# A change to a kernel

A Trainium2 kernel in raw Bass. Each change is traced through the code before it is run; then its result is given, and at the end why.

## The inputs

From the reference program:

~~~python
D_MODEL = 1024
BATCH = 1
SEQ = 512
DEPTH = 1
CHUNK = 64
N_META = 16
HEAD_DIM = 64
N_Q_HEADS = 8
N_KV_HEADS = 2
Q_PER_KV = N_Q_HEADS // N_KV_HEADS
ATTN_WIDTH = N_Q_HEADS * HEAD_DIM
KV_WIDTH = N_KV_HEADS * HEAD_DIM
WINDOW = 128
WINDOW_CHUNKS = WINDOW // CHUNK
LRU_WIDTH = D_MODEL // 2
LRU_BLOCKS = 8
LRU_BLOCK = LRU_WIDTH // LRU_BLOCKS
CONV_WIDTH = 4
LRU_C = 8.0
MIX_WIDTH = ATTN_WIDTH + LRU_WIDTH
IN_WIDTH = ATTN_WIDTH + 2 * KV_WIDTH + 2 * LRU_WIDTH
D_FF = 2816
EPS = 1e-6
ATTN_SCALE = HEAD_DIM ** -0.5
NEG_INF = -1e30
kernel_name = "hymba_rglru_swa_sink_macaron"
_drawn_inputs = setup_inputs
def setup_inputs(seed: int = 0) -> dict:
    key = jax.random.key(seed)
    ks = jax.random.split(key, 26)
    f32 = jnp.float32
    def nrm(k, shape, scale):
        return jax.random.normal(k, shape, f32) * scale
    def gain(k, shape):
        return 1.0 + 0.05 * jax.random.normal(k, shape, f32)
    a0 = jax.random.uniform(ks[14], (DEPTH, LRU_WIDTH), f32, minval=0.9, maxval=0.999)
    sig = a0 ** (1.0 / LRU_C)
    lru_lambda = jnp.log(sig) - jnp.log1p(-sig)
    return {
        "x": nrm(ks[0], (BATCH, SEQ, D_MODEL), 1.0),
        "meta_tokens": nrm(ks[1], (N_META, D_MODEL), 1.0),
        "ffn1_norm": gain(ks[2], (DEPTH, D_MODEL)),
        "ffn1_w_gate": nrm(ks[3], (DEPTH, D_MODEL, D_FF), D_MODEL ** -0.5),
        "ffn1_w_up": nrm(ks[4], (DEPTH, D_MODEL, D_FF), D_MODEL ** -0.5),
        "ffn1_w_down": nrm(ks[5], (DEPTH, D_FF, D_MODEL), D_FF ** -0.5),
        "mix_norm": gain(ks[6], (DEPTH, D_MODEL)),
        "w_in": nrm(ks[7], (DEPTH, D_MODEL, IN_WIDTH), D_MODEL ** -0.5),
        "attn_sinks": nrm(ks[8], (DEPTH, N_Q_HEADS), 1.0),
        "conv_w": nrm(ks[9], (DEPTH, CONV_WIDTH, LRU_WIDTH), CONV_WIDTH ** -0.5),
        "conv_b": nrm(ks[10], (DEPTH, LRU_WIDTH), 0.02),
        "lru_wa": nrm(ks[11], (DEPTH, LRU_BLOCKS, LRU_BLOCK, LRU_BLOCK), LRU_BLOCK ** -0.5),
        "lru_ba": nrm(ks[12], (DEPTH, LRU_BLOCKS, LRU_BLOCK), 0.02),
        "lru_wx": nrm(ks[13], (DEPTH, LRU_BLOCKS, LRU_BLOCK, LRU_BLOCK), LRU_BLOCK ** -0.5),
        "lru_bx": nrm(ks[15], (DEPTH, LRU_BLOCKS, LRU_BLOCK), 0.02),
        "lru_lambda": lru_lambda,
        "attn_out_norm": gain(ks[16], (DEPTH, ATTN_WIDTH)),
        "lru_out_norm": gain(ks[17], (DEPTH, LRU_WIDTH)),
        "w_out": nrm(ks[18], (DEPTH, MIX_WIDTH, D_MODEL), MIX_WIDTH ** -0.5),
        "ffn2_norm": gain(ks[19], (DEPTH, D_MODEL)),
        "ffn2_w_gate": nrm(ks[20], (DEPTH, D_MODEL, D_FF), D_MODEL ** -0.5),
        "ffn2_w_up": nrm(ks[21], (DEPTH, D_MODEL, D_FF), D_MODEL ** -0.5),
        "ffn2_w_down": nrm(ks[22], (DEPTH, D_FF, D_MODEL), D_FF ** -0.5),
        "final_norm": gain(ks[23], (D_MODEL,)),
    }
def setup_inputs(seed=0):
    import zlib
    import numpy as np
    out = dict(_drawn_inputs(seed))
    spreads = {}
    factors = {'attn_sinks': 8.0, 'lru_ba': 8.0, 'lru_bx': 8.0, 'ffn2_norm': 3.917}
    for name, (base, spread) in spreads.items():
        noise = np.random.default_rng([zlib.crc32(name.encode()), seed]).standard_normal(out[name].shape)
        drawn = base * np.exp(spread * noise) if base else spread * noise
        out[name] = __import__('jax').numpy.asarray(drawn.astype(out[name].dtype))
    for name, factor in factors.items():
        out[name] = (out[name] * factor).astype(out[name].dtype)
    return out
~~~

## The kernel

This version passes the check below. Parts that the changes do not touch are left out, as marked.

~~~python
import math
from contextlib import ExitStack
import concourse.bass as bass
from concourse import mybir
F32 = mybir.dt.float32
F32R = mybir.dt.float32r
ALU = mybir.AluOpType
ACT = mybir.ActivationFunctionType
AX_X = mybir.AxisListType.X
P = 128
D_MODEL, SEQ, N_META, D_FF = 1024, 512, 16, 2816
CHUNK, HEAD_DIM, LRU_WIDTH, CONV_WIDTH = 64, 64, 512, 4
EPS, LRU_C = 1e-6, 8.0
ATTN_SCALE = HEAD_DIM ** -0.5
L = N_META + SEQ
KD = D_MODEL // P
J = D_FF // P
HJ = J // 2
NB = LRU_WIDTH // P
NC = SEQ // CHUNK
KEYS = N_META + 2 * CHUNK
ATTN_WIDTH = NB * P
SLOTS, RAW = 4, 2
HALF = KD // 2 * P
U_GU = (0, 82)
U_DOWN = (44, 126)
U_IN, U_OUT = 60, 74
O_QUERY, O_X, O_GATE, O_BRANCH, O_OUT = 2, 6, 10, 18, 22
TURNS = 2 * J // SLOTS
READS_MIX = TURNS + KD // 2
OUT_PAIRS = (0, 1, 3)
READS_OUT = (READS_MIX + O_OUT // 2, READS_MIX + O_OUT // 2, TURNS, TURNS)
READS_FFN2 = tuple(READS_OUT[q] + (len(range(OUT_PAIRS.index(q), 2 * NB, 3)) if q in OUT_PAIRS else 0)
                   for q in range(4))
ALL = [(0, 0, L // 2), (1, L // 2, L // 2)]
REAL = [(0, N_META, SEQ)]
VEC = {}
_at = 0
for _name, _n in (("ffn1", KD), ("mix", KD), ("ffn2", KD), ("final", KD), ("attn", NB), ("lru", NB),
                  ("conv_w", CONV_WIDTH * NB), ("conv_b", NB), ("ba", NB), ("bx", NB), ("lam", NB), ("sink", NB)):
    VEC[_name] = _at
    _at += _n
NVEC = _at
def keys(c):
    return KEYS if c else KEYS - CHUNK
def build_layer(nc, x_t, ffn1_gu, ffn1_down, w_in, w_out, ffn2_gu, ffn2_down, gate_w, vecs, out_t):
    with ExitStack() as ctx:
        def sb(name, shape, dt=F32, where=ctx):
            return where.enter_context(nc.sbuf_tensor(name, shape, dt))
        def sem(name):
            return ctx.enter_context(nc.semaphore(name))
# ... lines 52 to 57 left out
        rstd = sb("rstd", [P, L])
        square = sb("square", [P, L])
        sum_sq = sb("sum_sq", [P, L])
        ones = sb("ones", [P, P])
        vec = sb("vec", [P, NVEC])
        eps = sb("eps", [P, 1])
# ... lines 64 to 81 left out
        y_scaled = sb("y_scaled", [P, 2, SEQ])
        with ExitStack() as early:
            gelu = sb("gelu", [P, NB, SEQ], F32, early)
        yl_tail = sb("yl_tail", [P, NB, SEQ], F32R)
        yl_head = sb("yl_head", [P, NB, SEQ], F32R)
        v_win = sb("v_win", [P, NC, P])
        v_meta = sb("v_meta", [N_META, P])
        prob = sb("prob", [P, NB, KEYS])
        y_attn = sb("y_attn", [P, NB, SEQ])
        x_pad = sb("x_pad", [P, CONV_WIDTH - 1 + L])
        xc = sb("xc", [P, NB, L])
        r_a = sb("r_a", [P, NB, L])
        i_u = sb("i_u", [P, NB, L])
        a_sq = sb("a_sq", [P, L])
        gate_bd = sb("gate_bd", [P, 2, NB, P])
        ident = sb("ident", [P, P])
        small = sb("small", [P, 16, NB])
        rstd_attn = one_m_a2[:, 0, 0:SEQ]
        ps = [ctx.enter_context(nc.psum_tensor(f"ps{i}", [P, 2, 512], F32)) for i in range(4)]
        ps_c, ps_d = ps[2], ps[3]
        x_landed = [sem(f"x_landed{k}") for k in range(KD)]
        vec_landed, bd_landed = sem("vec_landed"), sem("bd_landed")
        w_landed = [sem(f"w_landed{r}") for r in range(RAW)]
        half_landed, half_head, half_tail = sem("half_landed"), sem("half_head"), sem("half_tail")
        head_made, tail_made = sem("head_made"), sem("tail_made")
        units_done = sem("units_done")
        pair_read = [sem(f"pair_read{q}") for q in range(4)]
        const_made, mixer_const = sem("const_made"), sem("mixer_const")
        h_ready, xg_head_made, xg_tail_made = sem("h_ready"), sem("xg_head_made"), sem("xg_tail_made")
        sum_zero, square_made, sum_made = sem("sum_zero"), sem("square_made"), sem("sum_made")
        norm_summed, rms_made, rstd_made = sem("norm_summed"), sem("rms_made"), sem("rstd_made")
# ... lines 113 to 117 left out
        k_windows, v_turned, v_kept = sem("k_windows"), sem("v_turned"), sem("v_kept")
        scores_made, bias_made = sem("scores_made"), sem("bias_made")
        exp_made, prob_made = sem("exp_made"), sem("prob_made")
        p_turned, p_kept, pm_kept = sem("p_turned"), sem("p_kept"), sem("pm_kept")
        pv_made, ya_kept, ya_squared = sem("pv_made"), sem("ya_kept"), sem("ya_squared")
        conv_made, ri_summed, ix_made = sem("conv_made"), sem("ri_summed"), sem("ix_made")
        a_made, om_made, root_made, u_made = sem("a_made"), sem("om_made"), sem("root_made"), sem("u_made")
        gelu_made = sem("gelu_made")
        yl_made, yl_squared = sem("yl_made"), sem("yl_squared")
        ya_head_made, ya_tail_made = sem("ya_head_made"), sem("ya_tail_made")
        yl_head_made, yl_tail_made = sem("yl_head_made"), sem("yl_tail_made")
        h_attn = sem("h_attn")
        out_made, stored = sem("out_made"), sem("stored")
        def unit_tiles(n):
            return HJ if (U_DOWN[0] <= n < U_IN or n >= U_DOWN[1]) else KD
        def col(name, i):
            return vec[:, VEC[name] + i:VEC[name] + i + 1]
        def plus(n, i, per):
            return n if i is None else i * per + n
        def block_of(t, k, i=None, per=0, cols=slice(0, L)):
            if i is None:
                return t[:, k, cols]
            return t[:, bass.ds(i * per + k, 1), cols].rearrange("p a n -> p (a n)")
        def by_piece(ap, pieces):
            return ap.rearrange("p (a n) -> p a n", a=len(pieces))
        def banks(pr, pieces):
            return pr[:, 0:len(pieces), 0:pieces[0][2]]
        def span(pieces):
            return slice(pieces[0][1], L)
        def gu_place(f, u):
            q = (0, 1, 3, 2)[u % SLOTS]
            return q, (0, READS_FFN2[q])[f] + u // SLOTS
        def down_place(f, m):
            return m % 2, (0, READS_FFN2[m % 2])[f] + TURNS + m // 2
        def mix_place(o):
            return o % 2, READS_MIX + o // 2
        def out_place(u):
            q = OUT_PAIRS[u % 3]
            return q, READS_OUT[q] + u // 3
        def wait_read(eng, place, i=None, more=1):
            q, before = place
            if before + more > 0:
                eng.wait_ge(pair_read[q], plus(before + more, i, 1))
        SUM_FFN1, SUM_MIX, SUM_ATTN, SUM_LRU, SUM_FFN2, SUM_FINAL = range(1, 7)
        block = ctx.enter_context(nc.Block())
        @block.sync
        def _(sp):
            def load(n, src, i=None):
                if n >= RAW:
                    sp.wait_ge(head_made, plus(n - RAW + 1, i, SLOTS))
                    sp.wait_ge(tail_made, plus(n - RAW + 1, i, SLOTS))
                if n == RAW:
                    sp.wait_ge(half_head, 1)
                    sp.wait_ge(half_tail, 1)
                sp.dma_start(w_raw[:, n % RAW, 0:unit_tiles(n) * P], src).then_inc(w_landed[n % RAW], 16)
            def sweep(first, u, turns, dram):
                with sp.Fori(0, turns) as i:
                    for s in range(SLOTS):
                        load(first + s, dram[bass.ds(i * SLOTS + (u + s), 1), :, :].rearrange("a p n -> (a p) n"), i)
            sp.dma_start(vec[:, :], vecs).then_inc(vec_landed, 16)
            sp.dma_start(h[:, 0, :], x_t[0, :, :]).then_inc(x_landed[0], 16)
            sp.dma_start(w_raw[:, 0, 0:HALF], ffn1_gu[0, :, 0:HALF]).then_inc(half_landed, 16)
            sp.dma_start(w_raw[:, 0, HALF:KD * P], ffn1_gu[0, :, HALF:KD * P]).then_inc(w_landed[0], 16)
            for k in range(1, KD):
                sp.dma_start(h[:, k, :], x_t[k, :, :]).then_inc(x_landed[k], 16)
            for u in range(1, SLOTS):
                load(u, ffn1_gu[u, :, :])
            sweep(SLOTS, SLOTS, 2 * J // SLOTS - 1, ffn1_gu)
            sweep(U_DOWN[0], 0, 2 * KD // SLOTS, ffn1_down)
            for u in range(SLOTS):
                load(U_IN + u, w_in[u, :, :])
            sp.wait_ge(mixer_const, 1)
            for half in (slice(0, 64), slice(64, P)):
                for g in range(2):
                    sp.dma_start(gate_bd[half, g, :, half], gate_w[half, g, :, :]).then_inc(bd_landed, 16)
            for u in range(SLOTS, U_OUT - U_IN):
                load(U_IN + u, w_in[u, :, :])
            for u in range(U_GU[1] - U_OUT):
                load(U_OUT + u, w_out[u, :, :])
            sweep(U_GU[1], 0, 2 * J // SLOTS, ffn2_gu)
            sweep(U_DOWN[1], 0, 2 * KD // SLOTS, ffn2_down)
            for m in range(KD):
                sp.wait_ge(out_made, m + 1)
                sp.dma_start(out_t[m, :, :], h[:, m, N_META:L]).then_inc(stored, 16)
            sp.wait_ge(stored, 16 * KD)
        @block.tensor
        def _(pe):
            def product(n, pr, tiles, rhs, pieces, i=None, start=True, stop=True, before=None, group=None):
                if n:
                    pe.wait_ge(head_made, plus(n + 1, i, SLOTS))
                    pe.wait_ge(tail_made, plus(n + 1, i, SLOTS))
                s = n % SLOTS
                group = group or tiles
                for t in range(tiles):
                    if n == 0 and t in (0, KD // 2):
                        pe.wait_ge(half_head if t == 0 else head_made, 1)
                        pe.wait_ge(half_tail if t == 0 else tail_made, 1)
                    if before is not None:
                        before(t)
                    head, tail = rhs(t)
                    w_h, w_t = w_head[:, s, t * P:(t + 1) * P], w_tail[:, s, t * P:(t + 1) * P]
                    for p, (w, x) in enumerate(((w_h, head), (w_h, tail), (w_t, head))):
                        for bank, t0, width in pieces:
                            mm = pe.matmul(pr[:, bank + t // group, 0:width], w, x[:, t0:t0 + width],
                                           start=start and p == 0 and t % group == 0,
                                           stop=stop and p == 2 and t % group == group - 1)
                mm.then_inc(units_done, 1)
            def sum_channels(dst, width, ap):
                return pe.matmul(dst[:, 0:width], ones[:, :], ap, start=True, stop=True)
            def norm_sum(v, pieces):
                pe.wait_ge(sum_made, KD * (v + 1) - 1)
                for bank, t0, width in pieces:
                    mm = sum_channels(ps_c[:, bank, :], width, sum_sq[:, t0:t0 + width])
                mm.then_inc(norm_summed, 1)
            def xg(t):
                return xg_head[:, t, :], xg_tail[:, t, :]
            def xg_ready(v):
                def before(t):
                    pe.wait_ge(xg_head_made, KD * v + t + 1)
                    pe.wait_ge(xg_tail_made, KD * v + t + 1)
                return before
            def ffn(f, pieces):
                v = 2 * f
                def sum_within(t):
                    if t == 2:
                        norm_sum(v, pieces)
                def four(u, i=None):
                    first = i is None
                    for s in range(SLOTS):
                        place = gu_place(f, u + s)
                        if first and s == SLOTS - 1:
                            pe.wait_ge(rms_made, SUM_FFN1 if f == 0 else SUM_FFN2)
                        wait_read(pe, place, i, more=0)
                        product(U_GU[f] + u + s, ps[place[0]], KD, xg, pieces, i,
                                before=(xg_ready(v) if s == 0 else sum_within if s == 2 else None) if first else None)
                four(0)
                with pe.Fori(0, TURNS - 1) as i:
                    four(SLOTS, i)
                def hid(part):
                    return lambda t: (hid_head[:, part * HJ + t, :], hid_tail[:, part * HJ + t, :])
                def hid_ready(part):
                    def before(t):
                        if part * HJ + t in (0, J - 1):
                            count = J * f + (J - 1 if part == 0 else J)
                            pe.wait_ge(hid_head_made, count)
                            pe.wait_ge(hid_tail_made, count)
                    return before
                with pe.Fori(0, 2 * KD // SLOTS) as i:
                    for s in range(SLOTS):
                        m, part = s // 2, s % 2
                        if part == 0:
                            wait_read(pe, down_place(f, m), i, more=0)
                        product(U_DOWN[f] + s, ps[m], HJ, hid(part), pieces, i, start=part == 0, stop=part == 1,
                                before=hid_ready(part) if m == 0 else None)
            pe.wait_ge(const_made, 1)
            ffn(0, ALL)
            def project(u, pieces, before=None, o=None):
                place = mix_place(u if o is None else o)
                wait_read(pe, place, more=0)
                product(U_IN + u, ps[place[0]], KD, xg, pieces, before=before)
            project(0, ALL, xg_ready(1))
            norm_sum(1, ALL)
            project(1, ALL)
            project(2, REAL)
            project(3, REAL)
            wait_read(pe, mix_place(1))
            pe.wait_ge(mixer_const, 2)
            for c in range(1, NC):
                t0 = N_META + (c - 1) * CHUNK
                pe.transpose(ps_d[:, c // 4, (c % 4) * P:(c % 4 + 1) * P], v_t[:, t0:t0 + P], ident[:, :])
            pe.transpose(ps_c[0:N_META, 0, 0:P], v_t[:, 0:N_META], ident[:, :]).then_inc(v_turned, 1)
            project(4, REAL)
            def scores(c):
                if c == 0:
# ... lines 292 to 298 left out
                for b in range(NB):
                    for g in range(2):
                        rows = slice(64 * g, 64 * g + 64)
                        mm = pe.matmul(ps_c[rows, b // 2, (b % 2) * KEYS:(b % 2) * KEYS + n],
                                       q_t[rows, b, c * CHUNK:(c + 1) * CHUNK], k_win[rows, w, 0:n],
                                       start=True, stop=True)
                mm.then_inc(scores_made, 1)
            def turn_probs(c):
                pe.wait_ge(prob_made, c + 1)
# ... lines 308 to 313 left out
                for b in range(NB):
                    mm = pe.transpose(ps_d[0:N_META, 1, b * P:(b + 1) * P], prob[:, b, 0:N_META], ident[:, :])
                mm.then_inc(p_turned, 1)
            def values(c):
                pe.wait_ge(p_kept, c + 1)
                pe.wait_ge(pm_kept, c + 1)
                n, w = keys(c) - N_META, max(c, 1)
                for g in range(2):
# ... lines 322 to 326 left out
                    mm = pe.matmul(dst, v_meta[:, rows], pm, start=False, stop=True)
                mm.then_inc(pv_made, 1)
            def lru_gates(b):
                pe.wait_ge(bd_landed, 64)
                pe.wait_ge(conv_made, b + 1)
                for g in range(2):
                    wait_read(pe, mix_place(O_GATE + 2 * b + g), more=0)
                    for bank, t0, width in ALL:
                        mm = pe.matmul(ps[g][:, bank, 0:width], gate_bd[:, g, b, :], xc[:, b, t0:t0 + width],
                                       start=True, stop=True)
                    mm.then_inc(ri_summed, 1)
            for s in range(NC + 2):
                def turn(t):
                    if t == 5 and 1 <= s <= NC:
                        turn_probs(s - 1)
# ... lines 342 to 357 left out
            for u in range(2 * NB):
                attn = u < NB
                head, tail = (ya_head, ya_tail) if attn else (yl_head, yl_tail)
                def before(t):
                    if u % NB == 0:
                        pe.wait_ge(ya_head_made if attn else yl_head_made, t % NB + 1)
                        pe.wait_ge(ya_tail_made if attn else yl_tail_made, t % NB + 1)
                    if u == 0 and t == 2:
                        pe.wait_ge(ya_squared, NC)
                        sum_channels(ps_c[:, 0, :], SEQ, sum_sq[:, N_META:L]).then_inc(norm_summed, 1)
                    if u == 3 and t == 2:
                        pe.wait_ge(yl_squared, 1)
                        sum_channels(ps_c[:, 1, :], SEQ, a_sq[:, 0:SEQ]).then_inc(norm_summed, 1)
                place = out_place(u)
                wait_read(pe, place, more=0)
                product(U_OUT + u, ps[place[0]], KD, lambda t: (head[:, t % NB, :], tail[:, t % NB, :]),
                        [(0, 0, SEQ)], before=before, group=NB)
            ffn(1, REAL)
            norm_sum(3, REAL)
        @block.scalar
        def _(act):
            def split_head(n, i=None):
                cols = unit_tiles(n) * P
                act.wait_ge(w_landed[n % RAW], plus(16 * (n // RAW + 1), i, 16 * SLOTS // RAW))
                if n >= SLOTS:
                    act.wait_ge(units_done, plus(n - SLOTS + 1, i, SLOTS))
                act.activation(w_head[:, n % SLOTS, 0:cols], w_raw[:, n % RAW, 0:cols], ACT.Copy).then_inc(head_made, 1)
            def fetch_table(function):
                act.activation(table_out[:, :], eps[:, 0:1], function)
            def root(which, src, dst, width):
                act.wait_ge(norm_summed, which)
                act.activation(dst, src, ACT.Sqrt, scale=1.0 / width, bias=eps[:, 0:1]).then_inc(rms_made, 1)
            def ffn(f, pieces):
                cols = span(pieces)
                def four(j, n, i=None):
                    for jj in (j, j + 1):
                        wait_read(act, gu_place(f, 2 * jj), i)
                        act.activation(gate_s[:, cols], gate_s[:, cols], ACT.Silu).then_inc(silu_made, 1)
                        split_head(n + 2 * (jj - j), i)
                        act.wait_ge(hid_made, plus(J * f + jj + 1, i, 2))
                        act.activation(block_of(hid_head, jj, i, 2, cols), up_s[:, cols],
                                       ACT.Copy).then_inc(hid_head_made, 1)
                        split_head(n + 2 * (jj - j) + 1, i)
                root(SUM_FFN1 if f == 0 else SUM_FFN2, banks(ps_c, pieces), by_piece(rstd[:, cols], pieces), D_MODEL)
                with act.Fori(0, TURNS - 1) as i:
                    four(0, U_GU[f] + SLOTS, i)
                four(J - 2, U_DOWN[f])
                def down(m, n, i=None):
                    if n is not None:
                        split_head(n, i)
                    if f == 0:
                        wait_read(act, down_place(f, m), i)
                        gain = vec[:, bass.ds(i * 2 + (VEC["mix"] + m), 1)] if i is not None else col("mix", m)
                        act.activation(block_of(xg_head, m, i, 2), block_of(h, m, i, 2), ACT.Copy,
                                       scale=gain).then_inc(xg_head_made, 1)
                    if n is not None:
                        split_head(n + 1, i)
                with act.Fori(0, 2 * KD // SLOTS - 1) as i:
                    for m in range(2):
                        down(m, U_DOWN[f] + SLOTS + 2 * m, i)
                for m in range(2):
                    down(KD - 2 + m, U_IN + 2 * m if f == 0 else None)
# ... lines 420 to 422 left out
            for k in range(KD):
                act.wait_ge(x_landed[k], 16)
                act.activation(xg_head[:, k, :], h[:, k, :], ACT.Copy, scale=col("ffn1", k)).then_inc(xg_head_made, 1)
                if k == 0:
                    act.wait_ge(half_landed, 16)
                    act.activation(w_head[:, 0, 0:HALF], w_raw[:, 0, 0:HALF], ACT.Copy).then_inc(half_head, 1)
                if k == 1:
                    act.wait_ge(w_landed[0], 16)
# ... lines 431 to 462 left out
            def keep_probs(c):
                n = keys(c) - N_META
                act.wait_ge(p_turned, c + 1)
                if c:
                    act.wait_ge(pv_made, c)
                act.activation(p_t[0:n, :], ps_d[0:n, 0, :], ACT.Copy).then_inc(p_kept, 1)
            def gate_sigmoids(b):
                for g, dst in ((0, r_a), (1, i_u)):
                    act.wait_ge(ri_summed, 2 * b + g + 1)
                    act.activation(by_piece(dst[:, b, :], ALL), banks(ps[g], ALL), ACT.Sigmoid,
                                   bias=col(("ba", "bx")[g], b)).then_inc(pair_read[g], 1)
            def decay(b):
                act.wait_ge(lru_consts, 2)
                act.activation(one_m_a2[:, b, :], r_a[:, b, :], ACT.Tanh, scale=small[:, 7, b:b + 1])
                act.activation(r_a[:, b, :], r_a[:, b, :], ACT.Exp, scale=small[:, 6, b:b + 1]).then_inc(act_chain, 1)
                act.wait_ge(act_chain, b + 1)
                if b:
                    act.wait_ge(om_made, b)
                act.activation(a_sq[:, :], r_a[:, b, :], ACT.Square).then_inc(a_made, 1)
            for s in range(NC + 1):
                if s and s != NB + 1:
# ... lines 484 to 498 left out
                if s == 7:
                    for b in range(NB):
                        act.wait_ge(om_made, b + 1)
                        act.activation(one_m_a2[:, b, :], one_m_a2[:, b, :], ACT.Sqrt).then_inc(root_made, 1)
            act.wait_ge(ya_kept, NC)
            for b in range(NB):
                act.activation(ya_head[:, b, :], y_attn[:, b, :], ACT.Copy, scale=col("attn", b)).then_inc(ya_head_made, 1)
            split_head(U_OUT + NB - 1)
            for b in range(NB):
                wait_read(act, mix_place(O_BRANCH + b))
                act.activation(gelu[:, b, :], gelu[:, b, :], ACT.Gelu_apprx_tanh).then_inc(gelu_made, 1)
            act.wait_ge(u_made, 1)
            root(SUM_ATTN, ps_c[:, 0, :], rstd_attn, ATTN_WIDTH)
            for b in range(NB):
                act.wait_ge(yl_made, b + 1)
                act.activation(yl_head[:, b, :], r_a[:, b, 0:SEQ], ACT.Copy, scale=col("lru", b)).then_inc(yl_head_made, 1)
                split_head(U_OUT + NB + b)
                if b == 2:
                    root(SUM_LRU, ps_c[:, 1, :], rstd[:, N_META:L], LRU_WIDTH)
            for u in range(NB):
                split_head(U_GU[1] + u)
                act.wait_ge(h_ready, u + 1)
                for k in (2 * u, 2 * u + 1):
                    act.activation(xg_head[:, k, N_META:L], h[:, k, N_META:L], ACT.Copy,
                                   scale=col("ffn2", k)).then_inc(xg_head_made, 1)
            ffn(1, REAL)
            root(SUM_FINAL, ps_c[:, 0, :], rstd[:, N_META:L], D_MODEL)
        @block.vector
        def _(dve):
            chained = [0]
            def chain(ins):
                chained[0] += 1
                ins.then_inc(dve_chain, 1)
                dve.wait_ge(dve_chain, chained[0])
            def split_tail(n, i=None):
                cols = unit_tiles(n) * P
                dve.wait_ge(head_made, plus(n + 1, i, SLOTS))
                dve.tensor_tensor(w_tail[:, n % SLOTS, 0:cols], w_raw[:, n % RAW, 0:cols],
                                  w_head[:, n % SLOTS, 0:cols].bitcast(F32), ALU.subtract).then_inc(tail_made, 1)
            def tail_of(dst, src, gain, head):
                return dve.scalar_tensor_tensor(out=dst, in0=src, scalar=gain, in1=head.bitcast(F32),
                                                op0=ALU.mult, op1=ALU.subtract)
            def invert(which, ap):
                dve.wait_ge(rms_made, which)
                dve.reciprocal(ap, ap).then_inc(rstd_made, 1)
                dve.wait_ge(rstd_made, which)
            def scaled(place, dst, pieces):
                q = place[0]
                dve.tensor_tensor(by_piece(dst, pieces), banks(ps[q], pieces),
                                  by_piece(rstd[:, span(pieces)], pieces), ALU.mult).then_inc(pair_read[q], 1)
            def ffn(f, pieces):
                cols = span(pieces)
                def four(j, n, i=None):
                    for jj in (j, j + 1):
                        dve.wait_ge(units_done, plus(U_GU[f] + 2 * jj + 1, i, SLOTS))
                        if jj:
                            dve.wait_ge(hid_made, plus(J * f + jj, i, 2))
                        scaled(gu_place(f, 2 * jj), gate_s[:, cols], pieces)
                        split_tail(n + 2 * (jj - j), i)
                        dve.wait_ge(units_done, plus(U_GU[f] + 2 * jj + 2, i, SLOTS))
                        if jj:
                            dve.wait_ge(hid_tail_made, plus(J * f + jj, i, 2))
                        scaled(gu_place(f, 2 * jj + 1), up_s[:, cols], pieces)
                        split_tail(n + 2 * (jj - j) + 1, i)
                invert(SUM_FFN1 if f == 0 else SUM_FFN2, rstd[:, cols])
                four(0, U_GU[f] + SLOTS)
                with dve.Fori(0, TURNS - 2) as i:
                    four(2, U_GU[f] + 2 * SLOTS, i)
                four(J - 2, U_DOWN[f])
                def down(m, n, i=None):
                    if n is not None:
                        split_tail(n, i)
                    dve.wait_ge(units_done, plus(U_DOWN[f] + 2 * m + 2, i, SLOTS))
                    hm = block_of(h, m, i, 2, cols)
                    dve.scalar_tensor_tensor(out=by_piece(hm, pieces), in0=banks(ps[m % 2], pieces), scalar=0.5,
                                             in1=by_piece(hm, pieces), op0=ALU.mult,
                                             op1=ALU.add).then_inc(pair_read[m % 2], 1)
                    if n is not None:
                        split_tail(n + 1, i)
                    if f == 0:
                        wait_read(dve, down_place(f, m), i)
                        dve.wait_ge(xg_head_made, plus(KD + m + 1, i, 2))
                        gain = vec[:, bass.ds(i * 2 + (VEC["mix"] + m), 1)] if i is not None else col("mix", m)
                        tail_of(block_of(xg_tail, m, i, 2), hm, gain, block_of(xg_head, m, i, 2)).then_inc(xg_tail_made, 1)
                with dve.Fori(0, 2 * KD // SLOTS - 1) as i:
                    for m in range(2):
                        down(m, U_DOWN[f] + SLOTS + 2 * m, i)
                for m in range(2):
                    down(KD - 2 + m, U_IN + 2 * m if f == 0 else None)
# ... lines 588 to 606 left out
            def vcols(name):
                return vec[:, VEC[name]:VEC[name] + NB]
# ... lines 609 to 631 left out
            def project(u, dst, pieces, o=None):
                dve.wait_ge(units_done, U_IN + u + 1)
                scaled(mix_place(u if o is None else o), dst, pieces)
# ... lines 635 to 648 left out
            def softmax_bias(c):
                dve.wait_ge(scores_made, c + 1)
                chain(dve.tensor_reduce(small[:, 13, :].rearrange("p (a b) -> p a b", a=2),
                                        ps_c[:, :, 0:2 * KEYS].rearrange("p a (b n) -> p a b n", b=2)[:, :, :, 0:keys(c)],
                                        AX_X, ALU.max))
                chain(dve.scalar_tensor_tensor(out=small[:, 8, :], in0=small[:, 13, :], scalar=-ATTN_SCALE,
                                               in1=small[:, 12, :], op0=ALU.mult, op1=ALU.min))
                dve.tensor_tensor(small[:, 10, :], vcols("sink"), small[:, 8, :], ALU.add).then_inc(bias_made, 1)
            def softmax_scale(c):
                n = keys(c)
                dve.wait_ge(exp_made, c + 1)
                chain(dve.tensor_tensor(small[:, 14, :], small[:, 9, :], small[:, 11, :], ALU.add))
                chain(dve.reciprocal(small[:, 15, :], small[:, 14, :]))
                dve.tensor_tensor(prob[:, :, 0:n], prob[:, :, 0:n],
                                  small[:, 15, :].unsqueeze(2).broadcast_to([P, NB, n]),
                                  ALU.mult).then_inc(prob_made, 1)
            def keep_meta_probs(c):
                dve.wait_ge(p_turned, c + 1)
                if c:
                    dve.wait_ge(pv_made, c)
                dve.tensor_copy(p_t_meta[:, :], ps_d[0:N_META, 1, :]).then_inc(pm_kept, 1)
            def keep_values(c):
                dve.wait_ge(pv_made, c + 1)
                dve.tensor_copy(y_attn[:, :, c * CHUNK:(c + 1) * CHUNK],
                                ps_d[:, 1, 0:NB * CHUNK].rearrange("p (b q) -> p b q", b=NB)).then_inc(ya_kept, 1)
# ... lines 674 to 688 left out
            def one_less_a_squared(b):
                dve.wait_ge(a_made, b + 1)
                dve.scalar_tensor_tensor(out=one_m_a2[:, b, :], in0=a_sq[:, :], scalar=1.0,
                                         in1=one_m_a2[:, b, :], op0=ALU.add, op1=ALU.mult).then_inc(om_made, 1)
            def states(b):
                dve.wait_ge(u_made, b + 1)
                chain(dve.tensor_tensor_scan(xc[:, b, :], r_a[:, b, :], i_u[:, b, :], 0.0, ALU.mult, ALU.add))
            for s in range(NC + 1):
# ... lines 697 to 721 left out
                if s == 8:
                    for b in range(NB):
                        dve.wait_ge(ya_head_made, b + 1)
                        tail_of(ya_tail[:, b, :], y_attn[:, b, :], col("attn", b), ya_head[:, b, :]).then_inc(ya_tail_made, 1)
                if s < NB:
                    if s:
# ... lines 728 to 733 left out
            def out_scaled(u, factor):
                dve.wait_ge(units_done, U_OUT + u + 1)
                place = out_place(u)
                dve.tensor_tensor(y_scaled[:, :, :], ps[place[0]][:, :, :],
                                  factor.unsqueeze(1).broadcast_to([P, 2, SEQ]), ALU.mult).then_inc(pair_read[place[0]], 1)
            def gated(b):
                states(b)
                dve.wait_ge(gelu_made, b + 1)
                dve.tensor_tensor(r_a[:, b, 0:SEQ], gelu[:, b, :], xc[:, b, N_META:L], ALU.mult).then_inc(yl_made, 1)
            for b in range(NB):
                gated(b)
            invert(SUM_ATTN, rstd_attn)
            for b in range(NB):
                dve.wait_ge(yl_head_made, b + 1)
                tail_of(yl_tail[:, b, :], r_a[:, b, 0:SEQ], col("lru", b), yl_head[:, b, :]).then_inc(yl_tail_made, 1)
                if b:
                    dve.wait_ge(h_attn, b)
                out_scaled(b, rstd_attn)
                split_tail(U_OUT + NB + b)
                if b == 2:
                    invert(SUM_LRU, rstd[:, N_META:L])
            dve.wait_ge(h_attn, NB)
            for u in range(NB):
                if u:
                    dve.wait_ge(h_ready, u)
                out_scaled(NB + u, rstd[:, N_META:L])
                wait_read(dve, out_place(NB + u))
                dve.tensor_tensor(h[:, 2 * u:2 * u + 2, N_META:L], h[:, 2 * u:2 * u + 2, N_META:L], y_scaled[:, :, :],
                                  ALU.add).then_inc(h_ready, 1)
                split_tail(U_GU[1] + u)
                dve.wait_ge(h_ready, u + 1)
                for k in (2 * u, 2 * u + 1):
                    dve.wait_ge(xg_head_made, 2 * KD + k + 1)
                    tail_of(xg_tail[:, k, N_META:L], h[:, k, N_META:L], col("ffn2", k),
                            xg_head[:, k, N_META:L]).then_inc(xg_tail_made, 1)
            ffn(1, REAL)
            invert(SUM_FINAL, rstd[:, N_META:L])
            for m in range(KD):
                dve.scalar_tensor_tensor(out=h[:, m, N_META:L], in0=h[:, m, N_META:L], scalar=col("final", m),
                                         in1=rstd[:, N_META:L], op0=ALU.mult, op1=ALU.mult).then_inc(out_made, 1)
        @block.gpsimd
        def _(pool):
            chained = [0]
            def chain(ins):
                chained[0] += 1
                ins.then_inc(pool_chain, 1)
                pool.wait_ge(pool_chain, chained[0])
            def identity():
                chain(pool.memset(ident[:, :], 0.0))
                pool.affine_select(out=ident[:, :], in_=ident[:, :], compare_op=ALU.not_equal, fill=1.0, base=0,
                                   pattern=[[-1, P]], channel_multiplier=1).then_inc(mixer_const, 1)
            def clear_sum(which):
                pool.wait_ge(norm_summed, which - 1)
                pool.memset(sum_sq[:, :], 0.0).then_inc(sum_zero, 1)
                pool.wait_ge(sum_zero, {SUM_MIX: 1, SUM_FFN2: 2, SUM_FINAL: 3}[which])
            def add_square(v, k, cols, i=None):
                hk = block_of(h, k, i, 2, cols)
                pool.tensor_tensor(square[:, cols], hk, hk, ALU.mult).then_inc(square_made, 1)
                pool.wait_ge(square_made, plus(KD * v + k + 1, i, 2))
                pool.tensor_tensor(sum_sq[:, cols], sum_sq[:, cols], square[:, cols], ALU.add).then_inc(sum_made, 1)
                pool.wait_ge(sum_made, plus(KD * v + k, i, 2))
            def ffn(f, pieces):
                cols = span(pieces)
                with pool.Fori(0, J // 2) as i:
                    for j in range(2):
                        pool.wait_ge(silu_made, plus(J * f + j + 1, i, 2))
                        wait_read(pool, gu_place(f, 2 * j + 1), i)
                        pool.tensor_tensor(up_s[:, cols], gate_s[:, cols], up_s[:, cols], ALU.mult).then_inc(hid_made, 1)
                        pool.wait_ge(hid_head_made, plus(J * f + j + 1, i, 2))
                        pool.tensor_tensor(block_of(hid_tail, j, i, 2, cols), up_s[:, cols],
                                           block_of(hid_head, j, i, 2, cols).bitcast(F32),
                                           ALU.subtract).then_inc(hid_tail_made, 1)
                v = 2 * f + 1
                clear_sum(SUM_MIX if f == 0 else SUM_FINAL)
                with pool.Fori(0, KD // 2) as i:
                    for m in range(2):
                        wait_read(pool, down_place(f, m), i)
                        add_square(v, m, cols, i)
            pool.memset(ones[:, :], 1.0)
            pool.memset(eps[:, :], EPS).then_inc(const_made, 1)
            ffn(0, ALL)
            pool.wait_ge(units_done, U_IN)
            pool.memset(gate_bd[:, :, :, :], 0.0).then_inc(mixer_const, 1)
            identity()
            pool.memset(x_pad[:, 0:CONV_WIDTH - 1], 0.0).then_inc(mixer_const, 1)
            pool.wait_ge(norm_summed, SUM_MIX)
            for c in range(NC):
                if c == 5:
                    for b in range(NB):
                        wait_read(pool, mix_place(O_GATE + 2 * b + 1))
                        pool.wait_ge(conv_made, b + 1)
                        pool.tensor_tensor(i_u[:, b, :], i_u[:, b, :], xc[:, b, :], ALU.mult).then_inc(ix_made, 1)
                t0 = c * CHUNK
                pool.wait_ge(ya_kept, c + 1)
                sq = square[:, 0:NB * CHUNK].rearrange("p (b q) -> p b q", b=NB)
                two = square[:, NB * CHUNK:NB * CHUNK + 2 * CHUNK].rearrange("p (b q) -> p b q", b=2)
# ... lines 830 to 834 left out
            for b in range(NB):
                pool.wait_ge(ix_made, b + 1)
                pool.wait_ge(root_made, b + 1)
                pool.tensor_tensor(i_u[:, b, :], i_u[:, b, :], one_m_a2[:, b, :], ALU.mult).then_inc(u_made, 1)
            lru_sum = a_sq[:, 0:SEQ]
            for b in range(NB):
                pool.wait_ge(yl_made, b + 1)
                yb = r_a[:, b, 0:SEQ]
                if b == 0:
# ... lines 844 to 848 left out
                    chain(ins)
                else:
                    ins.then_inc(yl_squared, 1)
            for b in range(NB):
                wait_read(pool, out_place(b))
                pool.tensor_tensor(h[:, 2 * b:2 * b + 2, N_META:L], h[:, 2 * b:2 * b + 2, N_META:L], y_scaled[:, :, :],
                                   ALU.add).then_inc(h_attn, 1)
            clear_sum(SUM_FFN2)
            for k in range(KD):
                pool.wait_ge(h_ready, k // 2 + 1)
                add_square(2, k, slice(N_META, L))
            ffn(1, REAL)
def kernel(x, meta_tokens, ffn1_norm, ffn1_w_gate, ffn1_w_up, ffn1_w_down, mix_norm, w_in, attn_sinks, conv_w, conv_b,
           lru_wa, lru_ba, lru_wx, lru_bx, lru_lambda, attn_out_norm, lru_out_norm, w_out, ffn2_norm, ffn2_w_gate,
           ffn2_w_up, ffn2_w_down, final_norm):
    import numpy as np
    import concourse.bacc as bacc
    from concourse.bass_utils import run_bass_kernel_spmd
    def tiles(w, rows, cols):
        return np.asarray(w).reshape(rows, P, cols, P).transpose(0, 2, 1, 3)
    def units(t):
        return np.ascontiguousarray(t.transpose(0, 2, 1, 3).reshape(t.shape[0], P, t.shape[1] * P))
    def gate_up(gate, up):
        both = np.stack([tiles(gate[0], KD, J), tiles(up[0], KD, J)])
        return units(both.transpose(2, 0, 1, 3, 4).reshape(2 * J, KD, P, P))
    def down(w):
        t = tiles(w[0], J, KD).reshape(2, HJ, KD, P, P)
        return units(t.transpose(2, 0, 1, 3, 4).reshape(2 * KD, HJ, P, P))
    def columns(a):
        return np.asarray(a).reshape(-1, P).T
    heads = np.arange(ATTN_WIDTH).reshape(2, NB, HEAD_DIM).transpose(1, 0, 2).reshape(-1)
    w = np.asarray(w_in[0])
    q, k, v, x_lru, branch = np.split(w, np.cumsum([ATTN_WIDTH, P, P, LRU_WIDTH]), axis=1)
    w_in_units = units(tiles(np.concatenate([k, v, q[:, heads], x_lru, branch], axis=1), KD, U_OUT - U_IN)
                       .transpose(1, 0, 2, 3))
    w = np.asarray(w_out[0])
    w = np.concatenate([w[0:ATTN_WIDTH][heads], w[ATTN_WIDTH:]])
    t = tiles(w, 2 * NB, KD).reshape(2, NB, KD // 2, 2, P, P)
    w_out_units = units(t.transpose(0, 2, 3, 1, 4, 5).reshape(2 * NB, KD, P, P))
    def gates(a):
        return np.asarray(a[0]).reshape(NB, P, 64).transpose(1, 0, 2)
    sinks = np.repeat(np.asarray(attn_sinks[0]).reshape(2, NB), 64, axis=0)
    vecs = np.concatenate([columns(a) for a in (
        ffn1_norm[0], mix_norm[0], ffn2_norm[0], final_norm, attn_out_norm[0][heads], lru_out_norm[0], conv_w[0],
        conv_b[0], lru_ba[0], lru_bx[0], lru_lambda[0])] + [sinks], axis=1)
    tokens = np.concatenate([np.asarray(meta_tokens), np.asarray(x[0])])
    arrays = {
        "x_t": tokens.T.reshape(KD, P, L),
        "ffn1_gu": gate_up(ffn1_w_gate, ffn1_w_up), "ffn1_down": down(ffn1_w_down),
        "w_in": w_in_units, "w_out": w_out_units,
        "ffn2_gu": gate_up(ffn2_w_gate, ffn2_w_up), "ffn2_down": down(ffn2_w_down),
        "gate_w": np.stack([gates(lru_wa), gates(lru_wx)], axis=1),
        "vecs": vecs,
    }
    arrays = {name: np.ascontiguousarray(a) for name, a in arrays.items()}
    nc = bacc.Bacc("TRN2", target_bir_lowering=False, num_devices=1)
    args = {name: nc.dram_tensor(name, a.shape, mybir.dt.from_np(a.dtype), kind="ExternalInput").ap()
            for name, a in arrays.items()}
    args["out_t"] = nc.dram_tensor("out_t", (KD, P, SEQ), F32, kind="ExternalOutput").ap()
    build_layer(nc, **args)
    r = run_bass_kernel_spmd(nc, [arrays], core_ids=[0])
    out = r.results[0]["out_t"]
    return np.ascontiguousarray(out.reshape(D_MODEL, SEQ).T)[None]
~~~

## The check

Each version is built for the chip and then run in the instruction-level simulator with its race detector on. The run must end, and the outputs must be finite and agree with the reference within bounds. A version can fail by a data race, a semaphore race, a deadlock, NaN or inf, wrong values, a read of memory that it has not written, or a refusal by the build. The simulator fills memory that was never written with NaN and refuses most reads of bytes that still belong to an earlier tile. The race detector takes semaphore waits and drains, with what follows from them, as order. Queue order serves between TensorE's matmuls and transposes, except in the row-tile case below; on another engine it does not order a compute instruction's write after an earlier compute instruction's read, whatever the distance. It also counts as data races, when nothing orders them, two engines on one PSUM bank and 32-partition quadrant, reads included; two matmuls from different row tiles of one tiling mode into one bank and quadrant; and two Pool instructions in which different Q7 cores both read or both write the same 16 partitions, the cores being counted from each operand's start partition. A wait on an engine's compute instruction covers its earlier compute instructions. Most reads of SBUF or PSUM bytes last written under another tensor's name are refused, padding included.

## Change 1, to the kernel above

~~~diff
--- before.py
+++ after.py
@@ -34,6 +34,9 @@
                    for q in range(4))
 ALL = [(0, 0, L // 2), (1, L // 2, L // 2)]
 REAL = [(0, N_META, SEQ)]
+POOL_OUT, DVE_OUT = (0, 1), (2, 3, 4, 5, 6, 7)
+OUT_ORDER = (2, 3, 4, 5, 0, 6, 7, 1)
+TB = SEQ // P
 VEC = {}
 _at = 0
 for _name, _n in (("ffn1", KD), ("mix", KD), ("ffn2", KD), ("final", KD), ("attn", NB), ("lru", NB),
@@ -96,6 +99,9 @@
         gate_bd = sb("gate_bd", [P, 2, NB, P])
         ident = sb("ident", [P, P])
         small = sb("small", [P, 16, NB])
+        rms_tok = square[:, 0:TB]
+        diagonal = y_scaled[:, 0, :]
+        last_chunk_sq = y_attn[:, 0, :]
         rstd_attn = one_m_a2[:, 0, 0:SEQ]
         ps = [ctx.enter_context(nc.psum_tensor(f"ps{i}", [P, 2, 512], F32)) for i in range(4)]
         ps_c, ps_d = ps[2], ps[3]
@@ -127,7 +133,9 @@
         ya_head_made, ya_tail_made = sem("ya_head_made"), sem("ya_tail_made")
         yl_head_made, yl_tail_made = sem("yl_head_made"), sem("yl_tail_made")
         h_attn = sem("h_attn")
-        out_made, stored = sem("out_made"), sem("stored")
+        last_square, identity_again, diagonal_made = sem("last_square"), sem("identity_again"), sem("diagonal_made")
+        rstd_spread, rstd_kept, gained = sem("rstd_spread"), sem("rstd_kept"), sem("gained")
+        out_made, pool_out_made, stored = sem("out_made"), sem("pool_out_made"), sem("stored")
         def unit_tiles(n):
             return HJ if (U_DOWN[0] <= n < U_IN or n >= U_DOWN[1]) else KD
         def col(name, i):
@@ -196,8 +204,11 @@
                 load(U_OUT + u, w_out[u, :, :])
             sweep(U_GU[1], 0, 2 * J // SLOTS, ffn2_gu)
             sweep(U_DOWN[1], 0, 2 * KD // SLOTS, ffn2_down)
-            for m in range(KD):
-                sp.wait_ge(out_made, m + 1)
+            for m in OUT_ORDER:
+                if m in POOL_OUT:
+                    sp.wait_ge(pool_out_made, POOL_OUT.index(m) + 1)
+                else:
+                    sp.wait_ge(out_made, DVE_OUT.index(m) + 1)
                 sp.dma_start(out_t[m, :, :], h[:, m, N_META:L]).then_inc(stored, 16)
             sp.wait_ge(stored, 16 * KD)
         @block.tensor
@@ -275,8 +286,11 @@
                 place = mix_place(u if o is None else o)
                 wait_read(pe, place, more=0)
                 product(U_IN + u, ps[place[0]], KD, xg, pieces, before=before)
-            project(0, ALL, xg_ready(1))
-            norm_sum(1, ALL)
+            def first_projection(t):
+                xg_ready(1)(t)
+                if t == 5:
+                    norm_sum(1, ALL)
+            project(0, ALL, first_projection)
             project(1, ALL)
             project(2, REAL)
             project(3, REAL)
@@ -373,7 +387,21 @@
                 product(U_OUT + u, ps[place[0]], KD, lambda t: (head[:, t % NB, :], tail[:, t % NB, :]),
                         [(0, 0, SEQ)], before=before, group=NB)
             ffn(1, REAL)
-            norm_sum(3, REAL)
+            def token_sums(squares, start):
+                for b in range(TB):
+                    mm = pe.matmul(ps_c[:, 0, 64 * b:64 * b + 64], squares[:, b * P:(b + 1) * P], ones[:, 0:64],
+                                   start=start and b == 0, stop=not start and b == TB - 1, skip_group_check=True)
+                return mm
+            pe.wait_ge(sum_made, 4 * KD - 2)
+            token_sums(sum_sq[:, N_META:L], True)
+            pe.wait_ge(last_square, 1)
+            token_sums(last_chunk_sq, False).then_inc(norm_summed, 1)
+            for b in range(TB):
+                pe.wait_ge(diagonal_made, b + 1)
+                cols = slice(b * P, (b + 1) * P)
+                mm = pe.matmul(ps_d[:, 0, cols], ones[:, :], diagonal[:, cols], start=True, stop=True)
+            mm.then_inc(rstd_spread, 1)
+            pe.matmul(ps_d[:, 1, :], ones[:, :], diagonal, start=True, stop=True).then_inc(rstd_spread, 1)
         @block.scalar
         def _(act):
             def split_head(n, i=None):
@@ -510,8 +538,10 @@
             act.wait_ge(u_made, 1)
             root(SUM_ATTN, ps_c[:, 0, :], rstd_attn, ATTN_WIDTH)
             for b in range(NB):
-                act.wait_ge(yl_made, b + 1)
-                act.activation(yl_head[:, b, :], r_a[:, b, 0:SEQ], ACT.Copy, scale=col("lru", b)).then_inc(yl_head_made, 1)
+                for y in (2 * b, 2 * b + 1):
+                    if y < NB:
+                        act.wait_ge(yl_made, y + 1)
+                        act.activation(yl_head[:, y, :], r_a[:, y, 0:SEQ], ACT.Copy, scale=col("lru", y)).then_inc(yl_head_made, 1)
                 split_head(U_OUT + NB + b)
                 if b == 2:
                     root(SUM_LRU, ps_c[:, 1, :], rstd[:, N_META:L], LRU_WIDTH)
@@ -522,7 +552,17 @@
                     act.activation(xg_head[:, k, N_META:L], h[:, k, N_META:L], ACT.Copy,
                                    scale=col("ffn2", k)).then_inc(xg_head_made, 1)
             ffn(1, REAL)
-            root(SUM_FINAL, ps_c[:, 0, :], rstd[:, N_META:L], D_MODEL)
+            fetch_table(ACT.Sqrt)
+            for m in POOL_OUT:
+                act.wait_ge(sum_made, 3 * KD + m)
+                act.activation(h[:, m, N_META:L], h[:, m, N_META:L], ACT.Copy, scale=col("final", m)).then_inc(gained, 1)
+            wait_read(act, down_place(1, KD - 1))
+            act.activation(last_chunk_sq, h[:, KD - 1, N_META:L], ACT.Square).then_inc(last_square, 1)
+            act.wait_ge(norm_summed, SUM_FINAL)
+            act.activation(rms_tok, ps_c[:, 0, 0:64 * TB].rearrange("p (b n) -> p b n", b=TB)[:, :, 0], ACT.Sqrt,
+                           scale=1.0 / D_MODEL, bias=eps[:, 0:1]).then_inc(rms_made, 1)
+            act.wait_ge(rstd_spread, 2)
+            act.activation(rstd[:, N_META:L], ps_d[:, 1, :], ACT.Copy).then_inc(rstd_kept, 1)
         @block.vector
         def _(dve):
             chained = [0]
@@ -744,8 +784,10 @@
                 gated(b)
             invert(SUM_ATTN, rstd_attn)
             for b in range(NB):
-                dve.wait_ge(yl_head_made, b + 1)
-                tail_of(yl_tail[:, b, :], r_a[:, b, 0:SEQ], col("lru", b), yl_head[:, b, :]).then_inc(yl_tail_made, 1)
+                for y in (2 * b, 2 * b + 1):
+                    if y < NB:
+                        dve.wait_ge(yl_head_made, y + 1)
+                        tail_of(yl_tail[:, y, :], r_a[:, y, 0:SEQ], col("lru", y), yl_head[:, y, :]).then_inc(yl_tail_made, 1)
                 if b:
                     dve.wait_ge(h_attn, b)
                 out_scaled(b, rstd_attn)
@@ -767,10 +809,15 @@
                     tail_of(xg_tail[:, k, N_META:L], h[:, k, N_META:L], col("ffn2", k),
                             xg_head[:, k, N_META:L]).then_inc(xg_tail_made, 1)
             ffn(1, REAL)
-            invert(SUM_FINAL, rstd[:, N_META:L])
-            for m in range(KD):
+            invert(SUM_FINAL, rms_tok)
+            dve.wait_ge(identity_again, 1)
+            for b in range(TB):
+                dve.tensor_scalar(diagonal[:, b * P:(b + 1) * P], ident[:, :], rms_tok[:, b:b + 1], None,
+                                  ALU.mult).then_inc(diagonal_made, 1)
+            dve.wait_ge(rstd_spread, 1)
+            for m in DVE_OUT:
                 dve.scalar_tensor_tensor(out=h[:, m, N_META:L], in0=h[:, m, N_META:L], scalar=col("final", m),
-                                         in1=rstd[:, N_META:L], op0=ALU.mult, op1=ALU.mult).then_inc(out_made, 1)
+                                         in1=ps_d[:, 0, :], op0=ALU.mult, op1=ALU.mult).then_inc(out_made, 1)
         @block.gpsimd
         def _(pool):
             chained = [0]
@@ -778,10 +825,10 @@
                 chained[0] += 1
                 ins.then_inc(pool_chain, 1)
                 pool.wait_ge(pool_chain, chained[0])
-            def identity():
+            def identity(made):
                 chain(pool.memset(ident[:, :], 0.0))
                 pool.affine_select(out=ident[:, :], in_=ident[:, :], compare_op=ALU.not_equal, fill=1.0, base=0,
-                                   pattern=[[-1, P]], channel_multiplier=1).then_inc(mixer_const, 1)
+                                   pattern=[[-1, P]], channel_multiplier=1).then_inc(made, 1)
             def clear_sum(which):
                 pool.wait_ge(norm_summed, which - 1)
                 pool.memset(sum_sq[:, :], 0.0).then_inc(sum_zero, 1)
@@ -805,16 +852,19 @@
                                            ALU.subtract).then_inc(hid_tail_made, 1)
                 v = 2 * f + 1
                 clear_sum(SUM_MIX if f == 0 else SUM_FINAL)
-                with pool.Fori(0, KD // 2) as i:
+                with pool.Fori(0, KD // 2 - 1) as i:
                     for m in range(2):
                         wait_read(pool, down_place(f, m), i)
                         add_square(v, m, cols, i)
+                for m in range(KD - 2, KD - f):
+                    wait_read(pool, down_place(f, m))
+                    add_square(v, m, cols)
             pool.memset(ones[:, :], 1.0)
             pool.memset(eps[:, :], EPS).then_inc(const_made, 1)
             ffn(0, ALL)
             pool.wait_ge(units_done, U_IN)
             pool.memset(gate_bd[:, :, :, :], 0.0).then_inc(mixer_const, 1)
-            identity()
+            identity(mixer_const)
             pool.memset(x_pad[:, 0:CONV_WIDTH - 1], 0.0).then_inc(mixer_const, 1)
             pool.wait_ge(norm_summed, SUM_MIX)
             for c in range(NC):
@@ -858,6 +908,13 @@
                 pool.wait_ge(h_ready, k // 2 + 1)
                 add_square(2, k, slice(N_META, L))
             ffn(1, REAL)
+            pool.wait_ge(units_done, U_DOWN[1] + 2 * KD)
+            identity(identity_again)
+            pool.wait_ge(rstd_kept, 1)
+            for n, m in enumerate(POOL_OUT):
+                pool.wait_ge(gained, n + 1)
+                pool.tensor_tensor(h[:, m, N_META:L], h[:, m, N_META:L], rstd[:, N_META:L],
+                                   ALU.mult).then_inc(pool_out_made, 1)
 def kernel(x, meta_tokens, ffn1_norm, ffn1_w_gate, ffn1_w_up, ffn1_w_down, mix_norm, w_in, attn_sinks, conv_w, conv_b,
            lru_wa, lru_ba, lru_wx, lru_bx, lru_lambda, attn_out_norm, lru_out_norm, w_out, ffn2_norm, ffn2_w_gate,
            ffn2_w_up, ffn2_w_down, final_norm):
~~~

### Trace

1. The diff, hunk by hunk.
- New constants: `POOL_OUT` (0,1), `DVE_OUT` (2..7), `OUT_ORDER`, TB = 4.
- New aliases: `rms_tok` = `square[:, 0:4]`, `diagonal` = `y_scaled[:, 0, :]`, `last_chunk_sq` = `y_attn[:, 0, :]`.
- Seven new semaphores, among them `pool_out_made`.
- SP: stores follow `OUT_ORDER` and wait on `out_made` or `pool_out_made`.
- PE: `norm_sum(1, ALL)` moves into projection 0 at t == 5 (`ps_c`).
- PE tail: `token_sums` into `ps_c` bank 0, spreading matmuls into `ps_d` banks 0 and 1.
- ACT: `yl_head` copies go two per trip.
- ACT tail: in-place gain on `h[:, 0]` and `h[:, 1]`, Square of `h[:, 7]`, Sqrt into `rms_tok`, copy into `rstd`.
- DVE: `yl_tail` two per trip; the tail builds `diagonal` and scales blocks 2..7 from `ps_d` bank 0.
- Pool: `identity(made)`, shorter square loop plus a static remainder, a second identity, blocks 0 and 1 multiplied by `rstd`.

2. The `sum_made` count. `add_square(v, k)` increments and then waits `sum_made >= KD*v + k`. `norm_sum(v)` waits `KD*(v+1) - 1`: 7 for v = 0, 15 for v = 1. So v = 0 gives 7 increments, in left-out lines. For v = 1, k = 0 the count reaches 8, and k = 7 reaches 15. The value KD*v + k therefore means add k is complete. For v = 3: k = 0 gives 24, k = 1 gives 25, k = 6 gives 30.

3. The Pool square loop. `Fori(0, 3)` covers k = m + 2i = 0..5. The place is `plus(before+1, i, 1)`, which for i = 2, m = 1 matches `down_place(f, 5)`. The remainder `range(6, 8 - f)` gives 6, 7 for f = 0 and 6 alone for f = 1. PE waits `4*KD - 2` = 30, the last increment. `square_made` for v = 3, k = 6 waits 31, the running count. Both counts are reached.

4. The ACT gain. Can `h[:, m]` be scaled before Pool has squared it? `act.wait_ge(sum_made, 3*KD + m)` is 24 for m = 0 and 25 for m = 1, by step 2 the adds of k = 0 and 1. Each add follows its square through `pool.wait_ge(square_made, ...)`, and the square follows DVE's write through `wait_read`. The gain is ordered after both. Pool's multiply waits `gained`, and the store waits `pool_out_made`.

5. The Square of block 7. `wait_read(act, down_place(1, 7))` orders it after DVE's residual write. Its target `y_attn[:, 0, :]` was last read by ACT for `ya_head`, by DVE for `ya_tail` and by Pool's chunk squares. `ya_head_made`, `ya_tail_made` and `ya_squared` are all waited on by PE in the output projection, which precedes the down units that lead to this `pair_read` value. DVE overwrites `h[:, 7]` only after `rstd_spread`, downstream of `last_square`.

6. `token_sums` in `ps_c` bank 0. The first matmul has `start` and writes columns 0:64. The Trainium skill, PSUM — Partial Sum Buffer, states that such a matmul clears the written-bits of the whole bank on the quadrants it writes, and that later matmuls overwrite where bits are clear and add where set. So b = 1, 2, 3 overwrite columns 64:128, 128:192, 192:256, and the second pass adds on all four. Output partition p of block b is the sum for token 128b + p. Is bank 0 free? FFN2 pair 2 is last used at u = 43 and read by DVE's `scaled`. DVE's later `down` increments `pair_read`, Pool waits on it, and `sum_made` 30 follows, so the old read is covered.

7. `rms_tok` inside `square`. Pool's last access to `square` is add k = 6. PE waits 30, increments `norm_summed` to 6, and ACT waits `SUM_FINAL` = 6. The Sqrt reads columns 0, 64, 128, 192, shape [128, 4], and writes through the name `square`. `rms_made` reaches 6 and `invert` waits 6, then `rstd_made` 6, which orders the pointer read `rms_tok[:, b:b+1]` after the reciprocal.

8. The second identity. `units_done >= 126 + 16` = 142 is the last unit, so PE's transposes, the earlier readers of `ident`, are complete. The memset is chained before `affine_select`, and DVE waits `identity_again`. The early allocation lines are left out, so no overlap of `ident` can be traced. `diagonal` lies in `y_scaled`, whose last reader is DVE's add, covered by `dve.wait_ge(h_ready, u + 1)`.

9. The spreading matmuls. `ones.T @ diagonal` gives, on every partition, column n = rstd of token n. Trip b waits `diagonal_made >= b + 1` and writes columns 128b:128b+128 of bank 0; each `start` clears bits only, and nothing accumulates. `rstd_spread` 1 rides on the last of them, and matmuls complete in order. Does the fifth matmul collide with DVE's reads? It writes `ps_d[:, 1, :]`, a different 2 KiB bank, read by ACT alone after value 2. DVE reads bank 0 alone, with one PSUM input. Pair 3's last read (u = 42) precedes `diagonal_made` on DVE.

10. DVE's in-place writes of `h[:, 2..7]`. Pool's squares of blocks 2..6 lie before `sum_made` 30, which leads to `rstd_spread`. DVE's own residual writes lie before its `rstd_made` wait. ACT's write of `rstd` follows DVE's last `scaled` read by the same chain. Pool waits `rstd_kept`. SP waits `out_made` 1..4, `pool_out_made` 1, `out_made` 5, 6, `pool_out_made` 2. Each semaphore has one producing engine, and `stored` ends at 128.

11. `norm_sum(1)` at t == 5. It writes `ps_c`, while projection 0 accumulates in `ps[0]` (`mix_place(0)`), so the open group keeps its bits. It waits `sum_made` 15, which needs DVE's `down` for block 7, and that needs `units_done` 60, already issued. The path holds `split_tail(U_IN + 2)`, whose head waits `units_done` 59 and its load. Nothing depends on unit 60 ending, so no cycle forms. `clear_sum(SUM_FFN2)` and the Pool wait on `SUM_MIX` see the same counts.

12. The paired `yl` copies. ACT trip 0 waits `yl_made` 1, 2, trip 1 waits 3, 4. All four `gated(b)` precede `invert(SUM_ATTN)` on DVE and need only `gelu_made`, from ACT, and `u_made`, from Pool behind ACT's `root_made`; these ACT instructions are issued earlier. DVE trip 1 waits `yl_head_made` 4, which sits behind `split_head(U_OUT + 4)`; that needs `units_done` 75 and its load, both independent of DVE trip 1, since `split_tail` of earlier units precedes it. Block order 0..3 is kept, so PE's `t % NB + 1` waits still name block t. Each copy writes its own block.

13. Weighing. No printed access was found unordered, every wait count is reachable, and the arithmetic is gain times rstd as before. The riskiest new access is ACT's in-place gain on `h[:, 0]` and `h[:, 1]`, closed by `act.wait_ge(sum_made, 3 * KD + m)`. Next comes the shared `ps_c` bank, closed by `start=start and b == 0`. Residual doubt lies in the left-out allocation lines and the build's handling of the new operands. The version is expected to pass.

Verdict before the run: it passes the check (chance of passing: 80 in 100).

### Result

The version passed the check.

## Why change 1 passed

A near version failed with a data race:

~~~text
PsumBankConflict: PSUM bank conflict (core 0): Activation READ(ps3) and the earlier DVE READ(ps3) both use PSUM bank 6, partitions 0-31, and nothing orders them: the earlier instruction is DVE instruction #442 and engine Activation is only synchronized with DVE instructions through #437.
[cut]
~~~

From that version to this one:

~~~diff
--- before.py
+++ after.py
@@ -35,6 +35,6 @@
 ALL = [(0, 0, L // 2), (1, L // 2, L // 2)]
 REAL = [(0, N_META, SEQ)]
-POOL_OUT, DVE_OUT = (0, 1, 2), (3, 4, 5, 6, 7)
-OUT_ORDER = (3, 4, 0, 5, 6, 1, 7, 2)
+POOL_OUT, DVE_OUT = (0, 1), (2, 3, 4, 5, 6, 7)
+OUT_ORDER = (2, 3, 4, 5, 0, 6, 7, 1)
 TB = SEQ // P
 VEC = {}
@@ -391,5 +391,5 @@
                 for b in range(TB):
                     mm = pe.matmul(ps_c[:, 0, 64 * b:64 * b + 64], squares[:, b * P:(b + 1) * P], ones[:, 0:64],
-                                   start=start, stop=not start, skip_group_check=True)
+                                   start=start and b == 0, stop=not start and b == TB - 1, skip_group_check=True)
                 return mm
             pe.wait_ge(sum_made, 4 * KD - 2)
@@ -397,6 +397,10 @@
             pe.wait_ge(last_square, 1)
             token_sums(last_chunk_sq, False).then_inc(norm_summed, 1)
-            pe.wait_ge(diagonal_made, 1)
-            pe.matmul(ps_d[:, 0, :], ones[:, :], diagonal, start=True, stop=True).then_inc(rstd_spread, 1)
+            for b in range(TB):
+                pe.wait_ge(diagonal_made, b + 1)
+                cols = slice(b * P, (b + 1) * P)
+                mm = pe.matmul(ps_d[:, 0, cols], ones[:, :], diagonal[:, cols], start=True, stop=True)
+            mm.then_inc(rstd_spread, 1)
+            pe.matmul(ps_d[:, 1, :], ones[:, :], diagonal, start=True, stop=True).then_inc(rstd_spread, 1)
         @block.scalar
         def _(act):
@@ -558,6 +562,6 @@
             act.activation(rms_tok, ps_c[:, 0, 0:64 * TB].rearrange("p (b n) -> p b n", b=TB)[:, :, 0], ACT.Sqrt,
                            scale=1.0 / D_MODEL, bias=eps[:, 0:1]).then_inc(rms_made, 1)
-            act.wait_ge(rstd_spread, 1)
-            act.activation(rstd[:, N_META:L], ps_d[:, 0, :], ACT.Copy).then_inc(rstd_kept, 1)
+            act.wait_ge(rstd_spread, 2)
+            act.activation(rstd[:, N_META:L], ps_d[:, 1, :], ACT.Copy).then_inc(rstd_kept, 1)
         @block.vector
         def _(dve):
@@ -809,6 +813,6 @@
             dve.wait_ge(identity_again, 1)
             for b in range(TB):
-                ins = dve.tensor_scalar(diagonal[:, b * P:(b + 1) * P], ident[:, :], rms_tok[:, b:b + 1], None, ALU.mult)
-            ins.then_inc(diagonal_made, 1)
+                dve.tensor_scalar(diagonal[:, b * P:(b + 1) * P], ident[:, :], rms_tok[:, b:b + 1], None,
+                                  ALU.mult).then_inc(diagonal_made, 1)
             dve.wait_ge(rstd_spread, 1)
             for m in DVE_OUT:
~~~

The tightest spot is the tail, where ACT and DVE both need the spread rstd out of PSUM and nothing orders one after the other. In the near version both read `ps_d[:, 0, :]` behind `rstd_spread` 1. `ps_d` is `ps[3]`; each `ps` tensor holds two 2 KiB banks, so its half 0 is likely the message's bank 6. The message names an Activation read and an earlier DVE read of ps3: likely the copy into `rstd` and a `DVE_OUT` scaling. The rule comes from the Trainium skill, PSUM — Partial Sum Buffer: two engines on one bank and quadrant at once collide, read against read included, and readers can get wrong data. The message agrees.

This version adds `pe.matmul(ps_d[:, 1, :], ones[:, :], diagonal, ...)` and has ACT do `act.wait_ge(rstd_spread, 2)` and read `ps_d[:, 1, :]`. DVE then has one bank and ACT the other, each after its TensorE writer is complete. The kernel before the change read the final sum from PSUM on ACT alone, in `root(SUM_FINAL, ...)`.

The near version also set `start=start` on all four first-pass `token_sums` matmuls. By the same page each would clear the bank's bits, so the second pass would overwrite blocks 0 to 2 (the message shown does not report this). `start=start and b == 0` removes this. The simulator pass settles nothing about the chip.

The trace in hindsight. Step 9 decided it: it put ACT on `ps_d[:, 1, :]` after value 2 and DVE on bank 0 alone, the separation that the near version lacked. Step 6 closed the shared `ps_c` bank. Step 13 ranked the in-place gain as riskiest and left the `ps_d` split unranked, though that is where the near version broke. Step 2 inferred the 7 increments for v = 0, whose lines are left out, from the count that `norm_sum` waits for, and step 8 could not trace an overlap of `ident`. The pass settles, for the simulator, both doubts of step 13: the allocations and the build's acceptance of the new operands.

To carry over. When a change gives a matmul result a second reader on another engine, list the PSUM bank and quadrants each engine reads and check that they share no quadrant of one bank, or that waits or drains, with what follows from them, order the reads. Waiting on the same producer count orders neither reader against the other.
